# A change to a kernel

A Trainium2 kernel in raw Bass. Each change is traced through the code before it is run; then its result is given, and at the end why.

## The inputs

From the reference program:

~~~python
D_MODEL = 1024
BATCH = 1
SEQ = 256
DEPTH = 2
RMS_EPS = 1e-6
CHUNK = 128
A_HEADS = 4
A_HEAD_DIM = D_MODEL // 8
A_WIDTH = A_HEADS * A_HEAD_DIM
B_GROUP = 16
B_WIDTH = D_MODEL // 2
B_GROUPS = B_WIDTH // B_GROUP
B_STATE = 64
DT_MIN = 1e-3
DT_MAX = 1e-1
AB_IN = 2 * A_WIDTH + B_WIDTH
AB_OUT = A_WIDTH + B_WIDTH
C_HEADS = 8
QK_NOPE = 128
QK_ROPE = 64
V_HEAD = 128
Q_LORA = 384
KV_LORA = 256
C_IN = Q_LORA + KV_LORA + QK_ROPE
ROPE_THETA = 10000.0
Q_BLOCK = 128
D_FF = 2816
N_EXPERTS = 8
TOP_K = 2
D_FF_EXPERT = 3584
MOE_BLOCK = 128
kernel_name = "hybrid_sgu_s5_mla_moe_encoder"
~~~

The reference program's inputs, by name, type and shape:

~~~text
x: float32 [1, 256, 1024]
c: float32 [1, 1024]
ada_w: float32 [2, 1024, 6144]
ada_b: float32 [2, 6144]
norm_mix_g: float32 [2, 1024]
norm_ffn_g: float32 [2, 1024]
final_g: float32 [1024]
ab_w_in: float32 [1, 1024, 1536]
sgu_v_g: float32 [1, 4, 128]
sgu_w_s: float32 [1, 4, 128, 128]
sgu_b_s: float32 [1, 4, 128]
s5_lam_re: float32 [1, 2, 32, 64]
s5_lam_im: float32 [1, 2, 32, 64]
s5_log_dt: float32 [1, 2, 32]
s5_b_re: float32 [1, 2, 32, 64, 16]
s5_b_im: float32 [1, 2, 32, 64, 16]
s5_c_re: float32 [1, 2, 32, 16, 64]
s5_c_im: float32 [1, 2, 32, 16, 64]
s5_d: float32 [1, 512]
s5_w_glu: float32 [1, 512, 512]
ab_w_out: float32 [1, 1024, 1024]
ffn_w1: float32 [1, 1024, 2816]
ffn_w3: float32 [1, 1024, 2816]
ffn_w2: float32 [1, 2816, 1024]
mla_w_in: float32 [1, 1024, 704]
mla_q_norm_g: float32 [1, 384]
mla_kv_norm_g: float32 [1, 256]
mla_w_uq: float32 [1, 384, 1536]
mla_w_ukv: float32 [1, 256, 2048]
mla_w_o: float32 [1, 1024, 1024]
moe_w_router: float32 [1, 1024, 8]
moe_w1: float32 [1, 8, 1024, 3584]
moe_w3: float32 [1, 8, 1024, 3584]
moe_w2: float32 [1, 8, 3584, 1024]
~~~

## The kernel

This version passes the check below. Parts that the changes do not touch are left out, as marked.

~~~python
import concourse.bass as bass
from concourse import mybir
from contextlib import ExitStack
F32 = mybir.dt.float32
F32R = mybir.dt.float32r
I32 = mybir.dt.int32
ALU = mybir.AluOpType
ACT = mybir.ActivationFunctionType
AX = mybir.AxisListType
P = 128
D, T = 1024, 256
KD, TT = D // P, T // P
EPS = 1e-6
HEADS_A = 4
STATE, GROUPS = 64, 32
QUADS = 4
S5_TILES = 32
BATCHES = S5_TILES // 2
F_DENSE = 2816 // P
HEADS, QT, KVT = 8, 3, 2
SCALE = (128 + 64) ** -0.5
E_N = 8
F_CHUNKS = 3584 // 512
SUB = 64
SUBS = T // SUB
SLOTS, ITEM = 7, 4096
TWO_PI = 6.283185307179586
ROUND = 12582912.0
OFF = 4096.0
SIZES = ([8 * 512] * 4 + [8 * 512] * 3 + [8 * 512] * 16 + [4 * 512] + [8 * 512] * 6
         + [8 * 512, 8 * 512, 4 * 1024] * 5 + [8 * 256, 8 * 256, 2 * 1024]
         + [8 * 512, 8 * 256, 3 * 1024, 3 * 512, 4096] + [8 * 512] * 2)
I_B, I_U, I_V, I_GLU, I_OUT, I_FFN, I_MLA, I_WO = 4, 5, 6, 23, (25, 27), 30, 48, (53, 54)
I_ADA = [0, 1, 2, 3] + list(range(7, 23)) + [24, 26, 28, 29]
I_MOE = 55
MOE_ITEMS = 3 * F_CHUNKS
COLS = {}
def _cols(table, spec):
    at = 0
    for name, n in spec:
        table[name] = (at, at + n)
        at += n
    return at
N_KEEP = _cols(COLS, [("c", 8), ("ada_b", 96), ("g_mix", 16), ("g_ffn", 16), ("g_fin", 8), ("g_sgu", 4),
                      ("d_skip", 4), ("g_q", 3), ("g_kv", 2), ("half_pi", 1), ("ident", P), ("step", 8), ("down", 8)])
COLS_A = {}
N_A = _cols(COLS_A, [("c_re", S5_TILES * 32), ("c_im", S5_TILES * 32),
                     ("lam_re", 32), ("lam_im", 32), ("log_dt", 32), ("w_s", 512), ("b_s", 512), ("iota", T)])
COLS_C = {}
N_C = _cols(COLS_C, [("cos", T), ("sin", T), ("rot", P)])
COLS_D = {}
N_D = _cols(COLS_D, [("router", 64), ("slot", SUBS * P), ("tri", P)])
def trunk(nc, x_in, keep_in, a_in, b_in, c_in, d_in, pre_in, moe_in, out, upto=4):
    ctx = ExitStack()
    with ctx:
        place = {}
        def sb(name, shape, dt=F32):
            place[name] = (nc.sbuf_base + 31) // 32 * 32
            return ctx.enter_context(nc.sbuf_tensor(name, shape, dt))
        def rounded(name, shape, skip=0):
            return nc.alloc_sbuf_tensor_at(f"{name}_r{skip}", shape, F32R, offset=place[name] + 4 * skip)
        def sem(name):
            return ctx.enter_context(nc.semaphore(name))
        ring = sb("ring", [P, SLOTS, ITEM])
# ... lines 65 to 75 left out
        ARENA = 17008
# ... lines 77 to 80 left out
        psum = ctx.enter_context(nc.psum_tensor("psum", [P, 8, 512], F32))
        bank = [psum[:, i, :] for i in range(8)]
        def kp(name):
            a, b = COLS[name]
            return keep[:, a:b]
        ident = kp("ident")
        class Phase:
            def __init__(self):
                self.at = 0
# ... lines 90 to 103 left out
        def ka(name):
            a, b = COLS_A[name]
            return pa[:, a:b]
# ... lines 107 to 151 left out
        rmax = ph.cut(2, 2)
        rsum = ph.cut(2, 2)
        rinv = ph.cut(2, 2)
        att = h
        ph = Phase()
        pd = ph.cut(N_D)
        router = pd[:, 0:64].rearrange("p (k e) -> p k e", k=KD)
        slot_no, tri = (pd[:, COLS_D[n][0]:COLS_D[n][1]] for n in ("slot", "tri"))
        h_tok = ph.cut(TT, D)
        pick = ph.cut(SUBS, TT, SUB)
        g_pick = ph.cut(SUBS, TT, P)
        spread = ph.cut(SUBS, 2 * T)
        hg = ph.cut(SUBS, KD, SUB)
        silu_e = ph.cut(SUBS, 256)
        act_e = ph.cut(SUBS, 256)
        act_t = ph.cut(SUBS, 256)
        ye = ph.cut(SUBS, 512)
        y_moe = ph.cut(KD, T)
        rt = ph.cut(14, TT, E_N)
        logit, is1, key, one1, rest, one2, taken, off_taken, gate_a, gate_b = (rt[:, i] for i in range(10))
        cnt, over = (rt[:, i, 0, :] for i in (10, 11))
        pos = ph.cut(TT, E_N + 1)
        gate = ph.cut(TT, E_N + 1)
        top = ph.cut(4, TT)
        gates = ph.cut(5, TT)
        plan = ph.cut(SUBS + 1, E_N + 1)
        plan_int = ctx.enter_context(nc.sbuf_tensor("plan_int", [1, SUBS + 1, E_N + 1], I32))
        x_in_s, keep_s, pa_s, pc_s, pd_s = (sem(n) for n in ("x_loaded", "keep_loaded", "a_loaded", "c_loaded", "d_loaded"))
        item_in = [sem(f"item_in{i}") for i in range(SLOTS)]
        items_used = sem("items_used")
        act_own, dve_own, pool_own = sem("act_own"), sem("dve_own"), sem("pool_own")
        cs_ready, ones_ready = sem("cs_ready"), sem("ones_ready")
        sq_ready, ss_ready, var_ready, rstd_ready, xn_ready, h_act, h_dve = (
            sem(n) for n in ("sq_ready", "ss_ready", "var_ready", "rstd_ready", "xn_ready", "h_act", "h_dve"))
        row_ready, row_copied = sem("row_ready"), sem("row_copied")
        col_ready, col_used, mod_ready = sem("col_ready"), sem("col_used"), sem("mod_ready")
        b_loaded = [sem("b_loaded0"), sem("b_loaded1")]
        uvb_ready, uvb_act = sem("uvb_ready"), sem("uvb_act")
        rev_ready = sem("rev_ready")
        vvar_ready, vstd_ready, v_ready = sem("vvar_ready"), sem("vstd_ready"), sem("v_ready")
        s_ready, s_used = sem("s_ready"), sem("s_used")
        exps_ready, angle_ready, sc1_ready = sem("exps_ready"), sem("angle_ready"), sem("sc1_ready")
        turn_ready, tab_ready = sem("turn_ready"), sem("tab_ready")
        cmat_ready = sem("cmat_ready")
        vw_ready, vw_used, xs_ready, c_done, yq_ready = (
            sem(n) for n in ("vw_ready", "vw_used", "xs_ready", "c_done", "yq_ready"))
        gelu_ready, glu_ready, sig_ready, ab_ready = (sem(n) for n in ("gelu_ready", "glu_ready", "sig_ready", "ab_ready"))
        proj_ready, x_updated = sem("proj_ready"), sem("x_updated")
        whi_ready, wlo_ready, hhi_ready, hlo_ready = (sem(n) for n in ("whi_ready", "wlo_ready", "hhi_ready", "hlo_ready"))
        up_ready, silu_ready, actf_ready, down_done = (sem(n) for n in ("up_ready", "silu_ready", "actf_ready", "down_done"))
        z_ready, z_act, zsq_ready, zss_ready, zvar_ready, zstd_ready, lat_ready = (
            sem(n) for n in ("z_ready", "z_act", "zsq_ready", "zss_ready", "zvar_ready", "zstd_ready", "lat_ready"))
        rk_done, rq_done, qk_mm, qk_act, qk_dve, rope_ready = (
            sem(n) for n in ("rk_done", "rq_done", "qk_mm", "qk_act", "qk_dve", "rope_ready"))
        score_ready, max_ready, exp_ready, probs_ready, pt_mm, pt_ready, o_mm, o_ready = (
            sem(n) for n in ("score_ready", "max_ready", "exp_ready", "probs_ready", "pt_mm", "pt_ready", "o_mm", "o_ready"))
        logit_mm, taken_ready, pos_mm, gexp_ready, gdiff_ready, plan_ready, route_ready = (
            sem(n) for n in ("logit_mm", "taken_ready", "pos_mm", "gexp_ready", "gdiff_ready", "plan_ready", "route_ready"))
        tok_mm, tok_act = sem("tok_mm"), sem("tok_act")
        def sems(name):
            return [sem(f"{name}{i}") for i in range(SUBS)]
        pick_ready, hg_mm, hg_ready, g_ready, spread_mm, spread_ready = (
            sems(n) for n in ("pick_ready", "hg_mm", "hg_ready", "g_ready", "spread_mm", "spread_ready"))
        e_up, e_silu, e_act, e_turned, e_copied, e_down, ye_ready, back_mm = (
            sems(n) for n in ("e_up", "e_silu", "e_act", "e_turned", "e_copied", "e_down", "ye_ready", "back_mm"))
        y_added = sem("y_added")
        stored = sem("stored")
        block = ctx.enter_context(nc.Block())
        SS_BANK = [2, 4, 0, 6, 0]
        N_NORM = {1: 1, 2: 2, 3: 3, 4: 4}[upto]
        def job_out(job):
            if job < 4:
                return qn[:, 2 * job:2 * job + 2, :]
            if job < 6:
                return qr[:, 2 * (job - 4):2 * (job - 4) + 2, :]
            if job < 10:
                return kn[:, 2 * (job - 6):2 * (job - 6) + 2, :]
            return vv[:, (job - 10) // 2, ((job - 10) % 2) * 512:((job - 10) % 2) * 512 + 512]
        def plan_of(eng, b):
            return (eng.value_load(plan_int[0:1, 0, bass.ds(b, 1)], min_val=1, max_val=SUBS),
                    [b] + [eng.value_load(plan_int[0:1, s, bass.ds(b, 1)], min_val=0, max_val=E_N) for s in range(1, SUBS)])
        def for_subs(eng, of, body, later_only=False):
            n_subs, n = of
            def rest_of(s):
                with eng.If(n_subs > s):
                    body(s, n[s])
                    if s + 1 < SUBS:
                        rest_of(s + 1)
            if not later_only:
                body(0, n[0])
            rest_of(1)
        def u_bank(c, s):
            return 2 if s == 1 else c % 2
        TURN_BANK, GATHER_BANK, SUM_BANK, BACK_BANK = 3, 1, 4, (3, 2, 3, 2)
        def ffn_piece(f, n, slots=None):
            c, r = f // 4, f % 4
            i = I_FFN + 3 * c + n
            v = slots[i % SLOTS][:, 0:SIZES[i]] if slots else ring[:, i % SLOTS, 0:SIZES[i]]
            if n == 2:
                return i, v[:, r * D:(r + 1) * D]
            return i, v.rearrange("p (k n) -> p k n", k=KD)[:, :, r * P:(r + 1) * P]
        def hi_piece(f, n):
            v = w_hi[:, f % 4, n, :]
            return v if n == 2 else v.rearrange("p (k n) -> p k n", k=KD)
        @block.sync
        def _(eng):
            eng.dma_start(keep[:, :], keep_in).then_inc(keep_s, 16)
            eng.dma_start(x[:, :, :], x_in).then_inc(x_in_s, 16)
            limit = [0, 30, 48, 55, 55][upto]
            for i in range(limit):
                if i >= SLOTS:
                    eng.wait_ge(items_used, i - SLOTS + 1)
                n = SIZES[i]
                eng.dma_start(ring[:, i % SLOTS, 0:n], pre_in[i, :, 0:n]).then_inc(item_in[i % SLOTS], 16)
                if i == 3:
                    eng.dma_start(pa, a_in).then_inc(pa_s, 16)
            if upto == 4:
                def expert_items(e, b):
                    for m in range(MOE_ITEMS):
                        i = I_MOE + m
                        eng.wait_ge(items_used, b * MOE_ITEMS + (i - SLOTS + 1))
                        eng.dma_start(ring[:, i % SLOTS, :], moe_in[e, m]).then_inc(item_in[i % SLOTS], 16)
                expert_items(0, 0)
                with eng.Fori(1, E_N) as b:
                    expert_items(b, b)
            eng.wait_ge(h_dve, 2 * (N_NORM + 1))
            eng.dma_start(out, h[:, :, :]).then_inc(stored, 16)
            eng.wait_ge(stored, 16)
        @block.gpsimd
        def _(eng):
            own = [0]
            def link(ins):
                own[0] += 1
                ins.then_inc(pool_own, 1)
                eng.wait_ge(pool_own, own[0])
            eng.dma_start(b_mat[:, 0], b_in[0]).then_inc(b_loaded[0], 16)
            eng.wait_ge(pa_s, 16)
            eng.wait_ge(angle_ready, 1)
            for b in range(BATCHES):
                q, dr, jp = b // 4, (b // 2) % 2, b % 2
                n = b // 2 + 1
                if b % 2 == 0 and n < BATCHES // 2:
                    if n >= 2:
                        eng.wait_ge(vw_ready, 2 * (n - 1))
# ... lines 296 to 314 left out
        def _(eng):
            own = [0]
            def link(ins):
                own[0] += 1
                ins.then_inc(act_own, 1)
                eng.wait_ge(act_own, own[0])
            def copy_row(a):
                eng.wait_ge(row_ready, a + 1)
                if a >= 2:
                    eng.wait_ge(col_ready, a - 1)
                eng.activation(row[:, a % 2, :], bank[a % 2][:, 0:P], ACT.Copy).then_inc(row_copied, 1)
            def norm(n, final=False):
                for k in range(0, KD, 2):
                    if n == 0:
                        eng.wait_ge(x_in_s, 16)
                    else:
                        eng.wait_ge(x_updated, KD * (n - 1) + k + 2)
                    eng.activation(sq[:, k:k + 2, :], x[:, k:k + 2, :], ACT.Square).then_inc(sq_ready, 1)
                if n == 0:
                    return
                norm_root(n)
                norm_apply(n, final)
            def norm_root(n):
                eng.wait_ge(var_ready, n + 1)
                eng.activation(rstd[:, :], var[:, :], ACT.Sqrt).then_inc(rstd_ready, 1)
            def norm_apply(n, final=False):
                if final:
                    return
                eng.wait_ge(mod_ready, (1, 2, 2, 3)[n])
                sh = (n // 2) * 48 + (n % 2) * 24
                for k in range(0, KD, 2):
                    if k % 4 == 0:
                        eng.wait_ge(xn_ready, 2 * n + (2 if k else 1))
                    ins = eng.activation(h[:, k, :], sq[:, k, :], ACT.Identity, bias=mod[:, sh + k:sh + k + 1],
                                         scale=gain[:, n, k:k + 1])
                    if k % 4:
                        ins.then_inc(h_act, 1)
            eng.wait_ge(keep_s, 16)
            link(eng.activation(cs[:, :], kp("c"), ACT.Silu))
            eng.activation(cs_rows[:, :, :], cs[:, :].unsqueeze(2).to_broadcast([P, KD, 32]), ACT.Copy).then_inc(cs_ready, 1)
            norm(0)
            for a in range(4):
                copy_row(a)
            norm_root(0)
            norm_apply(0)
            eng.wait_ge(pa_s, 16)
            link(eng.activation(dt, ka("log_dt"), ACT.Exp))
            eng.wait_ge(sc1_ready, 1)
            eng.activation(mag, tmp_a, ACT.Exp).then_inc(exps_ready, 1)
            eng.wait_ge(angle_ready, 1)
            eng.activation(s1, th, ACT.Sin, scale=TWO_PI)
            link(eng.activation(tmp_b, th, ACT.Abs))
            eng.activation(c1, tmp_b, ACT.Sin, bias=kp("half_pi"), scale=-TWO_PI).then_inc(exps_ready, 1)
            def tables(b):
                eng.wait_ge(turn_ready, b + 1)
                if b >= 2:
                    eng.wait_ge(c_done, b - 1)
                link(eng.activation(tab_s[:, b % 2], turn[:, b % 2], ACT.Sin, scale=TWO_PI))
                link(eng.activation(turn[:, b % 2], turn[:, b % 2], ACT.Abs))
                eng.activation(tab_c[:, b % 2], turn[:, b % 2], ACT.Sin, bias=kp("half_pi"), scale=-TWO_PI)\
                    .then_inc(tab_ready, 1)
            for i in range(2):
                eng.wait_ge(uvb_ready, i + 1)
                eng.activation(ub[:, 2 * i:2 * i + 2, :], bank[6 + i].rearrange("p (a b) -> p a b", a=2), ACT.Copy)\
                    .then_inc(uvb_act, 1)
            tables(0)
            tables(1)
            for i in range(2):
                eng.wait_ge(uvb_ready, i + 3)
                eng.activation(ua[:, 2 * i:2 * i + 2, :], bank[6 + i].rearrange("p (a b) -> p a b", a=2),
                               ACT.Gelu_apprx_tanh).then_inc(uvb_act, 1)
            for i in range(2):
                eng.wait_ge(uvb_ready, i + 5)
                eng.activation(va[:, i, :], bank[6 + i], ACT.Gelu_apprx_tanh).then_inc(uvb_act, 1)
            eng.wait_ge(vvar_ready, 1)
            eng.activation(vstat, vstat, ACT.Sqrt).then_inc(vstd_ready, 1)
            for b in range(BATCHES):
                copy_row(4 + b)
                if b + 2 < BATCHES:
                    tables(b + 2)
            eng.wait_ge(yq_ready, QUADS)
            eng.activation(ab[:, 4:8, :], ab[:, 4:8, :], ACT.Gelu_apprx_tanh).then_inc(gelu_ready, 1)
            for i in range(2):
                eng.wait_ge(glu_ready, i + 1)
                eng.activation(ub[:, 2 * i:2 * i + 2, :], bank[2 + i][:, :].rearrange("p (a b) -> p a b", a=2),
                               ACT.Sigmoid).then_inc(sig_ready, 1)
            def high_parts(f):
                if f >= 4:
                    eng.wait_ge(down_done, f - 3)
                for n in range(3):
                    i, w = ffn_piece(f, n)
                    if f % 4 == 0:
                        eng.wait_ge(item_in[i % SLOTS], 16 * (i // SLOTS + 1))
                    eng.activation(hi_piece(f, n), w, ACT.Copy).then_inc(whi_ready, 1)
            copy_row(20)
            copy_row(21)
            if upto >= 2:
                eng.wait_ge(ab_ready, 2)
                high_parts(0)
                high_parts(1)
            norm(1, upto == 1)
            if upto >= 2:
                for i in range(2):
                    eng.wait_ge(h_act, 3 + i)
                    eng.wait_ge(h_dve, 3 + i)
                    eng.activation(h_hi[:, 4 * i:4 * i + 4, :], h[:, 4 * i:4 * i + 4, :], ACT.Copy).then_inc(hhi_ready, 1)
            copy_row(22)
            copy_row(23)
            if upto >= 2:
                high_parts(2)
            if upto >= 2:
                for f in range(F_DENSE):
                    eng.wait_ge(up_ready, f + 1)
                    if f >= 4:
                        eng.wait_ge(actf_ready, f - 3)
                    eng.activation(silu_f[:, f % 4, :], bank[f % 4][:, 0:T], ACT.Silu).then_inc(silu_ready, 1)
                    if f + 3 < F_DENSE:
                        high_parts(f + 3)
                norm(2, upto == 2)
            if upto >= 3:
                for i in range(3):
                    eng.wait_ge(z_ready, i + 1)
                    eng.activation(z[:, 2 * i:2 * i + 2, :], bank[1 + i][:, :].rearrange("p (a b) -> p a b", a=2),
                                   ACT.Copy).then_inc(z_act, 1)
                eng.wait_ge(z_act, 3)
                eng.activation(sq[:, 0:5, :], z[:, 0:5, :], ACT.Square).then_inc(zsq_ready, 1)
                eng.wait_ge(zvar_ready, 1)
                eng.activation(rstd2, var2, ACT.Sqrt).then_inc(zstd_ready, 1)
                for job in range(0, 14, 2):
                    eng.wait_ge(qk_mm, job + 1)
                    eng.activation(job_out(job), bank[job % 4][:, :] if job >= 10 else
                                   bank[job % 4][:, :].rearrange("p (a b) -> p a b", a=2), ACT.Copy).then_inc(qk_act, 1)
                for hd in range(HEADS + 1):
                    if hd < HEADS:
                        eng.wait_ge(max_ready, hd + 1)
                        if hd >= 2:
                            eng.wait_ge(pt_mm, hd - 1)
                        for i in range(TT):
                            ins = eng.activation(probs[:, hd % 2, i, :], bank[hd % 2][:, i * T:(i + 1) * T], ACT.Exp,
                                                 bias=rmax[:, hd % 2, i:i + 1], scale=SCALE,
                                                 accum_out=rsum[:, hd % 2, i:i + 1])
                        ins.then_inc(exp_ready, 1)
                    if hd >= 1:
                        g = hd - 1
                        eng.wait_ge(pt_mm, g + 1)
                        if g >= 2:
# ... lines 461 to 470 left out
                def gathered(s, n):
                    eng.wait_ge(hg_mm[s], n + 1)
                    eng.activation(hg[:, s], bank[GATHER_BANK].rearrange("p (a b) -> p a b", a=KD), ACT.Copy)\
                        .then_inc(hg_ready[s], 1)
# ... lines 475 to 480 left out
                    def silu(s, n, c):
                        eng.wait_ge(e_up[s], n * F_CHUNKS + c + 1)
                        eng.activation(silu_e[:, s, :], bank[u_bank(c, s)][:, 0:256], ACT.Silu).then_inc(e_silu[s], 1)
                    def spread_out(s, n):
                        eng.wait_ge(spread_mm[s], n + 1)
                        eng.activation(spread[0:64, s, 0:T], bank[SUM_BANK + s][0:64, 0:T], ACT.Copy)
                        eng.activation(spread[64:128, s, T:2 * T], bank[SUM_BANK + s][64:128, 0:T], ACT.Copy)\
                            .then_inc(spread_ready[s], 1)
                    def turned(s, n, c):
                        eng.wait_ge(e_turned[s], n * F_CHUNKS + c + 1)
                        eng.activation(act_t[:, s, :], bank[TURN_BANK][:, 0:256], ACT.Copy).then_inc(e_copied[s], 1)
# ... lines 492 to 494 left out
                        def both(s, n):
                            turned(s, n, c)
                            silu(s, n, c + 1)
# ... lines 498 to 502 left out
        def _(eng):
            own = [0]
            def link(ins):
                own[0] += 1
                ins.then_inc(dve_own, 1)
                eng.wait_ge(dve_own, own[0])
            def norm(n, final=False):
                eng.wait_ge(ss_ready, n + 1)
                link(eng.tensor_scalar(var[:, :], bank[SS_BANK[n]][:, 0:T], 1.0 / D, EPS, ALU.mult, ALU.add))
                eng.reciprocal(var[:, :], var[:, :]).then_inc(var_ready, 1)
                if n == 0:
                    return
                norm_apply(n, final)
# ... lines 516 to 529 left out
            def make_gain(n):
                sc = (n // 2) * 48 + (n % 2) * 24 + 8
                g = kp("g_mix" if n % 2 == 0 else "g_ffn")[:, (n // 2) * 8:(n // 2) * 8 + 8]
                return eng.scalar_tensor_tensor(gain[:, n, :], mod[:, sc:sc + 8], 1.0, g, ALU.add, ALU.mult)
            def residual(gate_at, base_bank, ready, done, start=0, end=KD):
                for m in range(start, end):
                    eng.wait_ge(ready, done(m))
                    eng.scalar_tensor_tensor(x[:, m, :], bank[base_bank + m // 2][:, (m % 2) * T:(m % 2) * T + T],
                                             mod[:, gate_at + m:gate_at + m + 1], x[:, m, :], ALU.mult, ALU.add)\
                        .then_inc(x_updated, 1)
            def take_columns(a):
                eng.wait_ge(col_ready, a + 1)
                eng.tensor_tensor(mod[:, 4 * a:4 * a + 4], bank[a % 2][:, P:2 * P:32], kp("ada_b")[:, 4 * a:4 * a + 4],
                                  ALU.add).then_inc(col_used, 1)
                eng.wait_ge(col_used, a + 1)
# ... lines 545 to 547 left out
            for a in range(4):
                take_columns(a)
            link(make_gain(0))
            eng.sem_inc(mod_ready, 1)
# ... lines 552 to 587 left out
                eng.wait_ge(cmat_ready, 1)
            def norm_v():
                eng.wait_ge(uvb_act, 6)
                vsq = sq[:, 0:4, :].rearrange("p a (b c) -> p (a b) c", c=P)
                v8 = va.rearrange("p a (b c) -> p (a b) c", c=P)
                link(eng.tensor_tensor(vsq, v8, v8, ALU.mult))
                link(eng.tensor_reduce(vstat, vsq, AX.X, ALU.add))
                link(eng.tensor_scalar(vstat, vstat, 1.0 / P, EPS, ALU.mult, ALU.add))
                eng.reciprocal(vstat, vstat).then_inc(vvar_ready, 1)
                eng.wait_ge(vstd_ready, 1)
                eng.tensor_tensor(v8, v8, vstat.unsqueeze(2).to_broadcast([P, 8, P]), ALU.mult).then_inc(v_ready, 1)
            eng.wait_ge(h_act, 2)
            eng.wait_ge(h_dve, 2)
            output_matrices()
            eng.wait_ge(uvb_act, 2)
            for i in range(4):
                ins = eng.tensor_copy(ub_rev[:, i, :], ub[:, i, ::-1])
            ins.then_inc(rev_ready, 1)
            def gating():
                for g in range(HEADS_A):
                    eng.wait_ge(s_ready, g // 2 + 1)
                    src = bank[6 + g // 2][:, (g % 2) * T:(g % 2) * T + T].rearrange("p (a b) -> p a b", a=TT)
                    dst = s_tmp[:, g % 2, :].rearrange("p (a b) -> p a b", a=TT)
                    link(eng.scalar_tensor_tensor(dst, src, kp("g_sgu")[:, g:g + 1],
                                                  b_s[:, g, :].unsqueeze(1).to_broadcast([P, TT, P]), ALU.mult, ALU.add))
                    ins = eng.tensor_tensor(ab[:, g, :], ua[:, g, :], s_tmp[:, g % 2, :], ALU.mult)
                    link(ins)
                eng.sem_inc(s_used, 1)
            def combine(q):
                eng.wait_ge(c_done, 4 * (q + 1))
                yb = bank[6 + q % 2]
                link(eng.scalar_tensor_tensor(ab[:, 4 + q, :], ub[:, q, :], kp("d_skip")[:, q:q + 1], yb[:, 0:T],
                                              ALU.mult, ALU.add))
                eng.tensor_tensor(ab[:, 4 + q, :], ab[:, 4 + q, :], yb[:, T:2 * T][:, ::-1], ALU.add).then_inc(yq_ready, 1)
                eng.wait_ge(yq_ready, q + 1)
            for b in range(BATCHES):
                q, dr, jp = b // 4, (b // 2) % 2, b % 2
                tiles = [dr * 16 + q * 4 + 2 * jp + i for i in range(2)]
                first = 2 + 2 * (b % 2)
                v_ps = psum[:, first:first + 2, 0:T]
                w_ps = psum[:, first:first + 2, T:2 * T]
                s, c = tab_s[:, b % 2], tab_c[:, b % 2]
                eng.wait_ge(vw_ready, b + 1)
                eng.wait_ge(tab_ready, b + 1)
                eng.tensor_tensor(zr, v_ps, c, ALU.mult)
                eng.tensor_tensor(t1, w_ps, s, ALU.mult)
                eng.tensor_tensor(zi, w_ps, c, ALU.mult)
                eng.tensor_tensor(t2, v_ps, s, ALU.mult).then_inc(vw_used, 1)
                eng.wait_ge(vw_used, b + 1)
                eng.tensor_tensor(zr, zr, t1, ALU.add)
                link(eng.tensor_tensor(zi, zi, t2, ALU.subtract))
                for i, t in enumerate(tiles):
                    m = mag[:, t:t + 1].to_broadcast([P, T])
                    eng.tensor_tensor_scan(zr[:, i, :], m, zr[:, i, :], 0.0, ALU.mult, ALU.add)
                    ins = eng.tensor_tensor_scan(zi[:, i, :], m, zi[:, i, :], 0.0, ALU.mult, ALU.add)
                link(ins)
                if b >= 2:
                    eng.wait_ge(c_done, b - 1)
                eng.tensor_tensor(xs_re[0][:, b % 2], zr, c, ALU.mult)
                eng.scalar_tensor_tensor(xs_re[1][:, b % 2], zi, -1.0, s, ALU.mult, ALU.mult)
                eng.tensor_tensor(xs_im[0][:, b % 2], zr, s, ALU.mult)
                eng.tensor_tensor(xs_im[1][:, b % 2], zi, c, ALU.mult).then_inc(xs_ready, 1)
                eng.wait_ge(xs_ready, b + 1)
                if b == 1:
                    norm_v()
                    gating()
                if b % 4 == 0 and b:
                    combine(b // 4 - 1)
                if b:
                    take_columns(4 + b - 1)
            combine(QUADS - 1)
            take_columns(19)
            make_gain(1)
            make_gain(2).then_inc(mod_ready, 1)
            eng.wait_ge(glu_ready, 2)
            for i in range(2):
                eng.wait_ge(sig_ready, i + 1)
                eng.tensor_tensor(ab[:, 4 + 2 * i:6 + 2 * i, :], ab[:, 4 + 2 * i:6 + 2 * i, :], ub[:, 2 * i:2 * i + 2, :],
                                  ALU.mult).then_inc(ab_ready, 1)
            def low_parts(f):
                for n in range(3):
                    w = ffn_piece(f, n)[1]
                    eng.wait_ge(whi_ready, 3 * f + n + 1)
                    eng.tensor_tensor(ffn_piece(f, n, ring_r)[1], w, hi_piece(f, n).bitcast(F32), ALU.subtract).then_inc(wlo_ready, 1)
            residual(16, 4, proj_ready, lambda m: m + 1, 0, 4)
            take_columns(20)
            if upto >= 2:
                low_parts(0)
                low_parts(1)
            residual(16, 4, proj_ready, lambda m: m + 1, 4, KD)
            take_columns(21)
            norm(1, upto == 1)
            if upto >= 2:
                for i in range(2):
                    eng.wait_ge(hhi_ready, i + 1)
                    k = slice(4 * i, 4 * i + 4)
                    eng.tensor_tensor(h_lo[:, k, :], h[:, k, :], h_hi[:, k, :].bitcast(F32), ALU.subtract)\
                        .then_inc(hlo_ready, 1)
            take_columns(22)
            take_columns(23)
            make_gain(3).then_inc(mod_ready, 1)
            if upto >= 2:
                low_parts(2)
            if upto >= 2:
                for f in range(F_DENSE):
                    eng.wait_ge(silu_ready, f + 1)
                    if f >= 4:
                        eng.wait_ge(down_done, f - 3)
                    eng.tensor_tensor(act_hi[:, f % 4, :], silu_f[:, f % 4, :], bank[f % 4][:, T:2 * T], ALU.mult)
                    link(eng.tensor_tensor(act_f[:, f % 4, :], silu_f[:, f % 4, :], bank[f % 4][:, T:2 * T], ALU.mult))
                    eng.tensor_tensor(act_lo[:, f % 4, :], act_f[:, f % 4, :], act_hi[:, f % 4, :].bitcast(F32), ALU.subtract)\
                        .then_inc(actf_ready, 1)
                    if f + 3 < F_DENSE:
                        low_parts(f + 3)
                residual(40, 4, down_done, lambda m: F_DENSE)
                norm(2, upto == 2)
            if upto >= 3:
                eng.wait_ge(pc_s, 16)
                eng.wait_ge(zss_ready, 1)
                eng.tensor_scalar(var2[:, 0, :], bank[4][:, 0:T], 1.0 / (QT * P), EPS, ALU.mult, ALU.add)
                link(eng.tensor_scalar(var2[:, 1, :], bank[4][:, T:2 * T], 1.0 / (KVT * P), EPS, ALU.mult, ALU.add))
                eng.reciprocal(var2, var2).then_inc(zvar_ready, 1)
                eng.wait_ge(rk_done, 1)
                eng.tensor_tensor(rope_tmp[:, 0, :], z[:, 5, :], cos_t, ALU.mult)
                link(eng.tensor_tensor(rope_tmp[:, 1, :], bank[5][:, 0:T], sin_t, ALU.mult))
                link(eng.tensor_tensor(k_rope, rope_tmp[:, 0, :], rope_tmp[:, 1, :], ALU.add))
                eng.wait_ge(zstd_ready, 1)
                for k in range(QT + KVT):
                    g = kp("g_q")[:, k:k + 1] if k < QT else kp("g_kv")[:, k - QT:k - QT + 1]
                    ins = eng.scalar_tensor_tensor(z[:, k, :], z[:, k, :], g, rstd2[:, int(k >= QT), :], ALU.mult, ALU.mult)
                ins.then_inc(lat_ready, 1)
                for job in range(1, 14, 2):
                    eng.wait_ge(qk_mm, job + 1)
                    eng.tensor_copy(job_out(job), bank[job % 4][:, :] if job >= 10 else
                                    bank[job % 4][:, :].rearrange("p (a b) -> p a b", a=2)).then_inc(qk_dve, 1)
                eng.wait_ge(rq_done, 1)
                for i in range(2):
                    c2 = cos_t.unsqueeze(1).to_broadcast([P, 2, T])
# ... lines 726 to 755 left out
                def wide(v):
                    return v.unsqueeze(2).to_broadcast(b3)
                link(eng.tensor_copy(logit, bank[4][:, 0:16].rearrange("p (a b) -> p a b", a=TT)))
                def best(src, m, first):
                    link(eng.tensor_reduce(top[:, m, :], src, AX.X, ALU.max))
                    link(eng.tensor_tensor(is1, src, wide(top[:, m, :]), ALU.is_equal))
                    link(eng.tensor_tensor(key, is1, down, ALU.mult))
                    link(eng.tensor_reduce(top[:, m + 1, :], key, AX.X, ALU.max))
                    link(eng.tensor_tensor(first, key, wide(top[:, m + 1, :]), ALU.is_equal))
# ... lines 765 to 778 left out
                def pick_of(e):
                    def body(s, n):
                        for i in range(TT):
                            ins = eng.tensor_scalar(pick[:, s, i, :], slot_no[:, s * P:s * P + SUB],
                                                    pos[:, i, bass.ds(e, 1)], None, ALU.is_equal)
                        ins.then_inc(pick_ready[s], 1)
                    return body
# ... lines 786 to 803 left out
                    def gated_pick(s, n):
                        for i in range(TT):
                            ins = eng.tensor_scalar(g_pick[:, s, i, :], slot_no[:, s * P:(s + 1) * P], pos[:, i, bass.ds(b, 1)],
                                                    gate[:, i, bass.ds(b, 1)], ALU.is_equal, ALU.mult)
                        ins.then_inc(g_ready[s], 1)
                    def product(s, n, c):
                        eng.wait_ge(e_silu[s], n * F_CHUNKS + c + 1)
                        eng.tensor_tensor(act_e[:, s, :], silu_e[:, s, :], bank[u_bank(c, s)][:, 256:512], ALU.mult)\
                            .then_inc(e_act[s], 1)
# ... lines 813 to 816 left out
                    def sum_out(s, n):
                        eng.wait_ge(e_down[s], n + 1)
                        eng.tensor_copy(ye[:, s, :], bank[SUM_BANK + s]).then_inc(ye_ready[s], 1)
                    def add_back(s, n):
                        eng.wait_ge(y_added, (earlier + s) * 4 + 1)
                        for i in range(4):
                            eng.wait_ge(back_mm[s], n * 4 + i + 1)
                            two = y_moe.rearrange("p (a b) c -> p b a c", a=2)[:, i]
                            eng.tensor_tensor(two, two, bank[BACK_BANK[i]].rearrange("p (a b) -> p a b", a=2), ALU.add)\
                                .then_inc(y_added, 1)
# ... lines 827 to 836 left out
        def _(eng):
            def item(i, k):
                eng.wait_ge(item_in[i % SLOTS], 16 * (i // SLOTS + 1))
                n = SIZES[i]
                return ring[:, i % SLOTS, 0:n].rearrange("p (k n) -> p k n", k=k)
            def norm_sum(n):
                for k in range(KD):
                    if k % 2 == 0:
                        eng.wait_ge(sq_ready, KD // 2 * n + k // 2 + 1)
                    ins = eng.matmul(bank[SS_BANK[n]][:, 0:T], ones[:, :], sq[:, k, :], start=k == 0, stop=k == KD - 1)
                ins.then_inc(ss_ready, 1)
            def ada(a):
                w = item(I_ADA[a], KD)
                if a >= 2:
                    eng.wait_ge(col_used, a - 1)
                for k in range(KD):
                    for j in range(4):
                        ins = eng.matmul(bank[a % 2][32 * j:32 * j + 32, 0:P], cs_rows[:, k, :], w[:, k, j * P:(j + 1) * P],
                                         start=k == 0, stop=k == KD - 1, tile_position=(0, 32 * j))
                ins.then_inc(row_ready, 1)
                eng.wait_ge(row_ready, a + 1)
                eng.sem_inc(items_used, 1)
            def ada_turn(a):
                eng.wait_ge(row_copied, a + 1)
                eng.transpose(bank[a % 2][:, P:2 * P], row[:, a % 2, :], ident).then_inc(col_ready, 1)
            def h_ready(n, k=KD):
                if k % 4 == 0:
                    half = 2 if k >= 4 else 1
                    eng.wait_ge(h_act, 2 * n + half)
                    eng.wait_ge(h_dve, 2 * n + half)
            eng.wait_ge(ones_ready, 1)
            norm_sum(0)
            eng.wait_ge(cs_ready, 1)
            for a in range(4):
                ada(a)
                if a:
                    ada_turn(a - 1)
            ada_turn(3)
            def tiles4(i, base, ready):
                w = item(i, KD)
                for m in range(4):
                    for k in range(KD):
                        if i == I_B and m == 0:
                            h_ready(0, k)
                        ins = eng.matmul(bank[base + m // 2][:, (m % 2) * T:(m % 2) * T + T], w[:, k, m * P:(m + 1) * P],
                                         h[:, k, :], start=k == 0, stop=k == KD - 1)
                    if m == 3:
                        ins.then_inc(items_used, 1)
                        eng.wait_ge(items_used, i + 1)
                        eng.sem_inc(ready, 1)
                    elif m == 1:
                        ins.then_inc(ready, 1)
            def b_products(b):
                q, dr, jp = b // 4, (b // 2) % 2, b % 2
                if b == 0:
                    eng.wait_ge(uvb_act, 2)
                elif b >= 2:
                    eng.wait_ge(vw_used, b - 1)
                n = b // 2
                if jp == 0:
                    eng.wait_ge(b_loaded[n % 2], 16 * (n // 2 + 1))
                if dr:
                    eng.wait_ge(rev_ready, 1)
                src = ub_rev if dr else ub
                for i in range(2):
                    for o in range(2):
                        ins = eng.matmul(bank[2 + 2 * (b % 2) + i][:, o * T:(o + 1) * T],
                                         b_mat[:, n % 2, 2 * (2 * jp + i) + o, :], src[:, q, :], start=True, stop=True)
                ins.then_inc(vw_ready, 1)
            def c_products(b):
                q, dr, jp = b // 4, (b // 2) % 2, b % 2
                eng.wait_ge(xs_ready, b + 1)
                if q >= 2 and b % 4 == 0:
                    eng.wait_ge(yq_ready, q - 1)
                for n, (mat, xs) in enumerate(((c_re, xs_re[0]), (c_re, xs_re[1]), (c_im, xs_im[0]), (c_im, xs_im[1]))):
                    for i in range(2):
                        r, t = 32 * (2 * jp + i), dr * 16 + q * 4 + 2 * jp + i
                        ins = eng.matmul(bank[6 + q % 2][r:r + 32, dr * T:(dr + 1) * T], mat[:, t, :], xs[:, b % 2, i, :],
                                         start=n == 0, stop=n == 3, tile_position=(0, r))
                ins.then_inc(c_done, 1)
            tiles4(I_B, 6, uvb_ready)
            b_products(0)
            b_products(1)
            tiles4(I_U, 6, uvb_ready)
            w = item(I_V, KD)
            for i in range(TT):
                eng.wait_ge(uvb_act, 3 + i)
                for k in range(KD):
                    ins = eng.matmul(bank[6 + i], h[:, k, i * P:(i + 1) * P], w[:, k, :], start=k == 0, stop=k == KD - 1)
                ins.then_inc(uvb_ready, 1)
            eng.wait_ge(uvb_ready, 6)
            eng.sem_inc(items_used, 1)
            for b in range(BATCHES):
                ada(4 + b)
                if b:
                    ada_turn(4 + b - 1)
                if b == 0:
                    eng.wait_ge(v_ready, 1)
                    for g in range(HEADS_A):
                        for i in range(TT):
                            o = (g % 2) * T + i * P
                            ins = eng.matmul(bank[6 + g // 2][:, o:o + P], va[:, i, g * P:(g + 1) * P], w_s[:, g, :],
                                             start=True, stop=True)
                        if g % 2:
                            ins.then_inc(s_ready, 1)
                    eng.wait_ge(s_used, 1)
                    eng.wait_ge(cmat_ready, 1)
                c_products(b)
                if b + 2 < BATCHES:
                    b_products(b + 2)
            ada_turn(19)
            eng.wait_ge(gelu_ready, 1)
            w = item(I_GLU, 4)
            for m in range(4):
                for k in range(4):
                    ins = eng.matmul(bank[2 + m // 2][:, (m % 2) * T:(m % 2) * T + T], w[:, k, m * P:(m + 1) * P],
                                     ab[:, 4 + k, :], start=k == 0, stop=k == 3)
                if m % 2:
                    ins.then_inc(glu_ready, 1)
            eng.wait_ge(glu_ready, 2)
            eng.sem_inc(items_used, 1)
            def project(items, src, base, count, before=()):
                for i in range(2):
                    if before:
                        before[i]()
                    w = item(items[i], KD)
                    for m in range(4):
                        t = 4 * i + m
                        for k in range(KD):
                            ins = eng.matmul(bank[base + t // 2][:, (t % 2) * T:(t % 2) * T + T], w[:, k, m * P:(m + 1) * P],
                                             src[:, k, :], start=k == 0, stop=k == KD - 1)
                        if t % 2:
                            ins.then_inc(proj_ready, 2)
                    eng.wait_ge(proj_ready, count + 4 * i + 4)
                    eng.sem_inc(items_used, 1)
            eng.wait_ge(ab_ready, 2)
            def next_ada():
                ada_turn(20)
                ada(21)
            project(I_OUT, ab, 4, 0, (lambda: ada(20), next_ada))
            ada_turn(21)
            norm_sum(1)
            ada(22)
            ada(23)
            ada_turn(22)
            ada_turn(23)
            if upto >= 2:
                def up(f):
                    c, r = f // 4, f % 4
                    n = min(4, F_DENSE - 4 * c)
                    eng.wait_ge(wlo_ready, 3 * f + 2)
                    if f >= 4:
                        eng.wait_ge(actf_ready, f - 3)
                    elif f < 2:
                        eng.wait_ge(col_used, 23 + f)
                    for o, which in ((0, 0), (T, 1)):
                        high, low = hi_piece(f, which), ffn_piece(f, which, ring_r)[1]
                        for k in range(KD):
                            if f == 0 and which == 0 and k % 4 == 0:
                                eng.wait_ge(hlo_ready, k // 4 + 1)
                            for j, (w, v) in enumerate(((high, h_hi), (high, h_lo), (low, h_hi))):
                                ins = eng.matmul(bank[f % 4][:, o:o + T], w[:, k, :], v[:, k, :],
                                                 start=k == 0 and j == 0, stop=k == KD - 1 and j == 2)
                    ins.then_inc(up_ready, 1)
                    if r == n - 1:
                        eng.wait_ge(up_ready, f + 1)
                        eng.sem_inc(items_used, 2)
                def down(f):
                    c, r = f // 4, f % 4
                    n = min(4, F_DENSE - 4 * c)
                    eng.wait_ge(wlo_ready, 3 * f + 3)
                    high, low = hi_piece(f, 2), ffn_piece(f, 2, ring_r)[1]
                    eng.wait_ge(actf_ready, f + 1)
                    for m in range(KD):
                        for j, (w, v) in enumerate(((high, act_hi), (high, act_lo), (low, act_hi))):
                            ins = eng.matmul(bank[4 + m // 2][:, (m % 2) * T:(m % 2) * T + T], w[:, m * P:(m + 1) * P],
                                             v[:, f % 4, :], start=f == 0 and m % 2 == 0 and j == 0,
                                             stop=f == F_DENSE - 1 and j == 2, skip_group_check=True)
                    ins.then_inc(down_done, 1)
                    if r == n - 1:
                        eng.wait_ge(down_done, f + 1)
                        eng.sem_inc(items_used, 1)
                up(0)
                up(1)
                for f in range(F_DENSE):
                    down(f)
                    if f + 2 < F_DENSE:
                        up(f + 2)
                norm_sum(2)
            if upto >= 3:
                wa, wb = item(I_MLA, KD), item(I_MLA + 1, KD)
                for m in range(6):
                    w = wa[:, :, m * P:(m + 1) * P] if m < 4 else wb[:, :, (m - 4) * P:(m - 3) * P]
                    for k in range(KD):
                        if m == 0:
                            h_ready(2, k)
                        ins = eng.matmul(bank[1 + m // 2][:, (m % 2) * T:(m % 2) * T + T], w[:, k, :], h[:, k, :],
                                         start=k == 0, stop=k == KD - 1)
                    if m % 2:
                        ins.then_inc(z_ready, 1)
                eng.wait_ge(z_ready, 3)
                eng.sem_inc(items_used, 2)
                eng.wait_ge(zsq_ready, 1)
                for k in range(QT):
                    eng.matmul(bank[4][:, 0:T], ones[:, :], sq[:, k, :], start=k == 0, stop=k == QT - 1)
                for k in range(KVT):
                    ins = eng.matmul(bank[4][:, T:2 * T], ones[:, :], sq[:, QT + k, :], start=k == 0, stop=k == KVT - 1)
                ins.then_inc(zss_ready, 1)
                eng.wait_ge(pc_s, 16)
                eng.matmul(bank[5][:, 0:T], rot, z[:, 5, :], start=True, stop=True).then_inc(rk_done, 1)
                eng.wait_ge(lat_ready, 1)
                def job_begin(job):
                    if job >= 4:
                        if job % 2 == 0:
                            eng.wait_ge(qk_act, job // 2 - 1)
                        else:
                            eng.wait_ge(qk_dve, job // 2 - 1)
                def two_tiles(job, w, kt, src0, col):
                    job_begin(job)
                    for i in range(2):
                        for k in range(kt):
                            ins = eng.matmul(bank[job % 4][:, i * T:(i + 1) * T], w[:, k, col + i * P:col + (i + 1) * P],
                                             z[:, src0 + k, :], start=k == 0, stop=k == kt - 1)
                    ins.then_inc(qk_mm, 1)
                w = item(I_MLA + 2, QT)
                for job in range(4):
                    two_tiles(job, w, QT, 0, job * 2 * P)
                w = item(I_MLA + 3, QT)
                for job in range(4, 6):
                    two_tiles(job, w, QT, 0, (job - 4) * 2 * P)
                eng.wait_ge(qk_mm, 6)
                eng.sem_inc(items_used, 2)
                w = item(I_MLA + 4, 4)
                for job in range(6, 10):
# ... lines 1071 to 1086 left out
                def scores(hd):
                    if hd >= 2:
                        eng.wait_ge(exp_ready, hd - 1)
                    r = 64 * (hd % 2)
                    for i in range(TT):
                        o = bank[hd % 2][:, i * T:(i + 1) * T]
                        eng.matmul(o, qn[:, hd, i * P:(i + 1) * P], kn[:, hd, :], start=True, stop=False)
                        ins = eng.matmul(o, qr[r:r + 64, hd // 2, i * P:(i + 1) * P], k_rope[r:r + 64, :], start=False, stop=True)
                    ins.then_inc(score_ready, 1)
                def turn_probs(hd):
                    eng.wait_ge(probs_ready, hd + 1)
                    if hd >= 2:
                        eng.wait_ge(pt_ready, hd - 1)
                    for kt in range(TT):
                        for i in range(TT):
                            ins = eng.transpose(bank[2 + hd % 2][:, kt * T + i * P:kt * T + (i + 1) * P],
                                                probs[:, hd % 2, i, kt * P:(kt + 1) * P], ident)
                    ins.then_inc(pt_mm, 1)
                def values(hd):
                    eng.wait_ge(pt_ready, hd + 1)
                    if hd >= 2:
                        eng.wait_ge(o_ready, hd - 1)
                    for kt in range(TT):
                        ins = eng.matmul(bank[4 + hd % 2][:, 0:T], vv[:, kt, hd * P:(hd + 1) * P], probs_t[:, hd % 2, kt, :],
                                         start=kt == 0, stop=kt == TT - 1)
                    ins.then_inc(o_mm, 1)
# ... lines 1113 to 1144 left out
                def gather(s, n, of):
                    eng.wait_ge(pick_ready[s], n + 1)
                    if s:
                        eng.wait_ge(hg_ready[s - 1], of[1][s - 1] + 1)
                    for k in range(KD):
                        for i in range(TT):
                            ins = eng.matmul(bank[GATHER_BANK][:, k * SUB:(k + 1) * SUB], h_tok[:, i, k * P:(k + 1) * P],
                                             pick[:, s, i, :], start=i == 0, stop=i == TT - 1)
                    ins.then_inc(hg_mm[s], 1)
# ... lines 1154 to 1160 left out
                    def e_item(m, k):
                        i = I_MOE + m
                        eng.wait_ge(item_in[i % SLOTS], b * (16 * MOE_ITEMS // SLOTS) + 16 * (i // SLOTS + 1))
                        return ring[:, i % SLOTS, :].rearrange("p (k n) -> p k n", k=k)
                    def turn(s, n, c):
                        eng.wait_ge(e_act[s], n * F_CHUNKS + c + 1)
                        if s:
                            eng.wait_ge(e_copied[s - 1], now[1][s - 1] * F_CHUNKS + c + 1)
                        for q in range(2):
                            ins = eng.transpose(bank[TURN_BANK][:, q * P:(q + 1) * P], act_e[:, s, q * P:(q + 1) * P], ident)
                        ins.then_inc(e_turned[s], 1)
# ... lines 1172 to 1194 left out
                    def down(s, n, c, used):
                        w = e_item(DOWN_ITEM[c], 4)
                        eng.wait_ge(e_copied[s], n * F_CHUNKS + c + 1)
                        if c == 0:
                            eng.wait_ge(spread_ready[s], n + 1)
                        for t in range(4):
                            for j in range(2):
                                ins = eng.matmul(bank[SUM_BANK + s][64 * j:64 * j + 64, :],
                                                 act_t[:, s, (t % 2) * P + (t // 2) * 64:(t % 2) * P + (t // 2) * 64 + 64],
                                                 w[:, t, 512 * j:512 * j + 512], start=c == 0 and t == 0,
                                                 stop=c == F_CHUNKS - 1 and t == 3, tile_position=(0, 64 * j))
                                if s == 0 and t == 0 and j == 0:
                                    ins.then_inc(items_used, used)
                        if c == F_CHUNKS - 1:
                            ins.then_inc(e_down[s], 1)
                    def spread_turn(s, n):
                        eng.wait_ge(g_ready[s], n + 1)
                        for i in range(TT):
                            ins = eng.transpose(bank[SUM_BANK + s][:, i * P:(i + 1) * P], g_pick[:, s, i, :], ident)
                        ins.then_inc(spread_mm[s], 1)
# ... lines 1215 to 1236 left out
UP_ITEM, DOWN_ITEM, MOE_ORDER = [], [], []
# ... lines 1238 to 1244 left out
def layout(inp):
# ... lines 1246 to 1248 left out
    def col(v):
        return np.asarray(v, f).reshape(-1, P).T
    def tiles(w, n):
        k = w.shape[0] // P
        return w.reshape(k, P, w.shape[1]).transpose(1, 0, 2).reshape(P, -1)
# ... lines 1254 to 1256 left out
    def put(dst, table, name, v):
        s, e = table[name]
        dst[:, s:e] = v
# ... lines 1260 to 1297 left out
    put(pc, COLS_C, "cos", np.tile(np.cos(ang), (4, 1)))
    put(pc, COLS_C, "sin", np.tile(np.concatenate([-np.sin(ang), np.sin(ang)]), (2, 1)))
# ... lines 1300 to 1310 left out
    def item(i, w):
        pre[i, :, 0:w.shape[1]] = w
# ... lines 1313 to 1338 left out
    for n, (which, c) in enumerate(MOE_ORDER):
# ... lines 1340 to 1346 left out
def program(nc, shapes, upto=4):
    args = [nc.dram_tensor(f"in_{n}", s, F32, kind="ExternalInput").ap() for n, s in shapes.items()]
    out = nc.dram_tensor("out_0", (P, KD, T), F32, kind="ExternalOutput").ap()
    trunk(nc, *args, out, upto=upto)
def kernel(**inputs):
    import numpy as np
    import concourse.bacc as bacc
    from concourse.bass_utils import run_bass_kernel_spmd
    arrays = layout(inputs)
    nc = bacc.Bacc("TRN2", target_bir_lowering=False, num_devices=1)
    program(nc, {n: arrays[n].shape for n in ("x", "keep", "pa", "pb", "pc", "pd", "pre", "moe")})
    r = run_bass_kernel_spmd(nc, [{f"in_{n}": v for n, v in arrays.items()}], core_ids=[0])
    y = np.asarray(r.results[0]["out_0"])
    return np.ascontiguousarray(y.transpose(1, 0, 2).reshape(D, T).T).reshape(1, T, D)
~~~

## The check

Each version is built for the chip and then run in the instruction-level simulator with its race detector on. The run must end, and the outputs must be finite and agree with the reference within bounds. A version can fail by a data race, a semaphore race, a deadlock, NaN or inf, wrong values, a read of memory that it has not written, or a refusal by the build. The simulator fills memory that was never written with NaN and refuses most reads of bytes that still belong to an earlier tile.

## Change 1, to the kernel above

~~~diff
--- before.py
+++ after.py
@@ -999,7 +999,7 @@
                                                  start=k == 0 and j == 0, stop=k == KD - 1 and j == 2)
                     ins.then_inc(up_ready, 1)
                     if r == n - 1:
-                        eng.wait_ge(up_ready, f + 1)
+                        pass
                         eng.sem_inc(items_used, 2)
                 def down(f):
                     c, r = f // 4, f % 4
~~~

### Trace

1. There is one hunk, in `up(f)` on the TensorE queue. `eng.wait_ge(up_ready, f + 1)` becomes `pass`, and `eng.sem_inc(items_used, 2)` remains. It touches semaphores `up_ready` and `items_used`, and through them the `ring` slots of items 30+3c and 31+3c. No bank, shape or index changes.

2. When the branch runs: c = f // 4, r = f % 4, n = min(4, 22 - 4c). It is taken at f = 3, 7, 11, 15, 19 (r = 3) and f = 21 (c = 5, n = 2, r = 1). It is six trips, each adding 2.

3. Do the counts still work? Before the FFN, items 0 to 29 have been released, so `items_used` is 30. The order on the queue is up(0), up(1), down(0), up(2), down(1), up(3), down(2), up(4), down(3). up(3) takes the count to 32 and down(3) to 33. up(7) makes it 35 and down(7) 36; up(21) and down(21) end at 47 and 48. The totals are unchanged, so no wait starves.

4. Could this instead be a semaphore race on `items_used`? The printed increments all come from TensorE, and those around this one are `sem_inc`s in one program order. `down` still does `eng.wait_ge(down_done, f + 1)` before its own increment. Each threshold is therefore met by the same increment as before. That suspicion closes.

5. Who else needed the removed wait? Later TensorE work does not: `down(f)` waits `actf_ready` at f + 1, DVE raises that after `silu_ready`, and ScalarE raises `silu_ready` after `up_ready`. Bank f % 4 is covered by that chain, and bank reuse by `actf_ready, f - 3`. Only the release of the slots remains.

6. What does up(3) read? `ffn_piece(3, which, ring_r)[1]` gives items 30 and 31, slots 2 and 3, columns 384 to 511 of each k-block. The triple `(low, h_hi)` is read for k = 0 to 7 and both `which`, 16 of the 48 matmuls; the last matmul of all is such a read of item 31.

7. Does `ring_r` occupy the bytes of `ring`? Its definition is among the left-out lines. `rounded` places an F32R tensor at `place[name] + 4 * skip`, an alias by construction. `ring` takes 7 * 4096 * 4 = 114688 bytes per partition; a second copy would reach 229376 bytes, the whole 224 KiB, leaving nothing for `keep`, `x` or the arena. The low parts therefore lie in the ring slots, as `low_parts` also suggests by subtracting from `ring` into the same piece.

8. Who overwrites slot 2? On the sync queue, i = 37 has 37 % 7 = 2, and it waits `items_used >= 31`, then issues `eng.dma_start(ring[:, i % SLOTS, 0:n], pre_in[i, :, 0:n])`. Item 38 goes to slot 3 after `items_used >= 32`. up(3) raises the count from 30 to 32, so both loads are freed by this very increment.

9. Does queue order hold the increment until the matmuls finish? By the Trainium skill's PSUM page, semaphore operations are sequencer instructions, and the sequencer waits only for prior instructions to be dispatched, not completed. An increment trailing a matmul is not a completion signal. The matmul's own `ins.then_inc(up_ready, 1)` is one, but nothing on this queue now consumes it before the release.

10. Does another wait order the DMA after those reads? The sync loop waits on `items_used` alone. up(3) begins after `wlo_ready >= 11`, which orders the ScalarE and DVE accesses to the two slots but not these matmuls. The earlier `actf_ready` and `down_done` waits concern older f. Nothing closes it: item 37's write and up(3)'s slot 2 reads are unordered, as are item 38's write and the slot 3 reads.

11. Middle and last trips agree. up(11) releases items 36 and 37, letting items 43 and 44 into slots 1 and 2. up(21) releases 45 and 46, letting 52 and 53 into slots 3 and 4 while its matmuls may run.

12. Counts, PSUM reuse and semaphore ordering survive, so deadlock and a semaphore race are ruled out. The missing ordering exists in every schedule and is first met at up(3) against the load of item 37. Wrong values are possible if the load lands early, but a detector of unordered accesses should name the SBUF conflict first. The forecast is a data race.

Verdict before the run: it fails with a data race (chance of passing: 4 in 100).

### Result

The version failed with a data race.

~~~text
RaceCondition: Single-core race (core 0)
WRITE(ring) without proper synchronization with prior op READ(ring_r8192_51) which is PE instruction #1291, but this WRITE is only synchronized with PE instructions through #1264. The current op is SDMA packets on HWDGE queue of SP (qSPDynamicHW) engines 0,1,2,3,4,5,6,7,8,9,10,11,12,13,14,15 (#40 on engine 0).
Prior Instruction I-4995 :  PE Matmult out=[dt.float32@psum_set+1024:[[4096, 128], [1, 256]]] in=[dt.float32r@sq_r0_56_set:[[2048, 128], [1, 256]], dt.float32r@ring_r8192_51_set+256:[[4096, 128], [1, 128]]] start_tensor_calc=False stop_tensor_calc=False tile_size=(128, 128) tile_position=(0, 0) 
Current Instruction I-133 :  SP DMACopy wait:S[items_used]>=31 out=[dt.float32@ring_set+8192:[[28672, 128], [1, 4096]]] in=[dt.float32@in_pre_set+19398656:[[4096, 128], [1, 4096]]] queue=qSPDynamicHW mode=Copy oob_is_err=True cce_op=AluOpType.bypass single_packet=False ant_dge_precooked=True  update:S[item_in2]+=16
~~~

## Trying a fix

Steps 9 and 10 found this. Item 37's load, `items_used` >= 31, writes slot 2 at element offset 8192; PE instruction #1291 reads that slot through `ring_r8192_51`, while the load is ordered only after PE instructions through #1264. The release must follow completion of `up(f)`.

~~~diff
--- before.py
+++ after.py
@@ -999,7 +999,4 @@
                                                  start=k == 0 and j == 0, stop=k == KD - 1 and j == 2)
                     ins.then_inc(up_ready, 1)
-                    if r == n - 1:
-                        pass
-                        eng.sem_inc(items_used, 2)
                 def down(f):
                     c, r = f // 4, f % 4
@@ -1016,5 +1013,5 @@
                     if r == n - 1:
                         eng.wait_ge(down_done, f + 1)
-                        eng.sem_inc(items_used, 1)
+                        eng.sem_inc(items_used, 3)
                 up(0)
                 up(1)
~~~

The existing `down_done` wait in `down(f)` covers the earlier matmuls of `up(f)`, because matmuls complete in order, so the removed wait stays out. The new risk is starvation from a later release. Chunk c loads need `items_used` up to 26 + 3c, and the last `down` of chunk c - 2 already gives 27 + 3c; chunks 0 and 1 need at most 29 of the 30 present. The total after the dense FFN remains 48. Chance of passing: 95 in 100.

The patched version passed the check.

The run confirms that `down_done >= f + 1` before the single `sem_inc(items_used, 3)` closes the conflict in the simulator; the patched version was not run on a chip. The patch cures the fault and keeps the `up_ready` wait out. It gives up an overlap: the two slots stay held through the matmuls of `down(f - 1)`, of `up(f + 1)` where there is one, and the 24 of `down(f)`, since the queue runs these between `up(f)` and the new release. Releasing them in `down(f)` after its `actf_ready` wait would take only the matmuls of `down(f)` off that span, and no run tested it.

## Why change 1 failed

The rule is in the Trainium skill's PSUM page: a semaphore operation runs on the sequencer, which waits only for earlier engine instructions to be dispatched. Before the change, `eng.wait_ge(up_ready, f + 1)` held the release until the last matmul of `up(f)` completed, and since matmuls complete in program order, all earlier ones too. A chip has the same hazard: the DMA could replace weights still being read.

The trace in hindsight. The forecast was right. Steps 8 to 10 decided it: the thresholds 31 and 32, the sequencer-only increment, and no other wait on the load.

Step 12 is false in "first met at up(3) against the load of item 37". The reported read, #1291, is in `up(2)`: output offset 1024 is bank 2 and weight offset 256 is r = 2. The last completed work known to the increment is `up(1)`, through `actf_ready >= 2` in `down(1)`; the 24 matmuls of `down(0)` and three of `up(2)` make #1265 to #1291. Step 10 looked only at the reads of `up(3)`, which were equally uncovered.

Step 7 rested on the left-out definition of `ring_r`. The result settles that doubt: a read of `ring_r8192_51` conflicts with a write of `ring`. The patched version orders the reads of both groups before the release.

To carry over. When a wait between a matmul's completion increment and a separate `sem_inc` that frees a buffer is removed, find the newest matmul that another wait or an explicit drain proves complete; every later read of that buffer is exposed to the refilling DMA, earlier groups included.
